# Two-layer conditioned encoder: differential plus sliding-window attention, squared-ReLU MLP

A Trainium2 kernel in Tile, and a series of changes to it. Each change is traced through the code, then its result is given.

The kernel keeps the residual stream in eight `X` tiles and runs `mixer` and `mlp` twice, streaming weight rows by DMA through `rawp`. `gemm` splits each weight chunk into `hi` and `lo` float32r tiles in `wp`, and `mm3` accumulates three products in PSUM banks; the first two normalised chunks of layer 0's `mixer` instead go through as one plain float32 product each. Activations, partial sums and attention operands share the 2 KiB slots of tag `b`, and scratch tiles share tag `tmp`. The `ada_job` generators compute the modulation vectors in between, advanced by `feed` and `need`. Tile orders the engines through the tiles' reads and writes, and a tile waits for its slot until an earlier tile of its tag is released.

## The inputs

The reference program's inputs, by name, type and shape:

~~~text
x: float32 [1, 256, 2048]
c: float32 [1, 2048]
positions: int32 [1, 256]
ada_w: float32 [2, 2048, 12288]
ada_b: float32 [2, 12288]
norm_mix: float32 [2, 2048]
w_in: float32 [2, 2048, 4608]
diff_lambda: float32 [2, 4, 64]
diff_subln: float32 [2, 128]
swa_sink: float32 [2, 8]
w_out: float32 [2, 2048, 2048]
norm_mlp: float32 [2, 2048]
w_up: float32 [2, 2048, 8192]
w_down: float32 [2, 8192, 2048]
final_norm: float32 [2048]
~~~

## The kernel

This version passes the check below.

~~~python
import math
from collections import deque
from contextlib import ExitStack
import numpy as np
import concourse.bass as bass
import concourse.tile as tile
from concourse import mybir
from concourse._compat import with_exitstack
F32 = mybir.dt.float32
F32R = mybir.dt.float32r
BF16 = mybir.dt.bfloat16
I32 = mybir.dt.int32
AF = mybir.ActivationFunctionType
ALU = mybir.AluOpType
AX = mybir.AxisListType.X
PSUM = bass.MemoryType.PSUM
P = 128
S = 256
D = 2048
DEPTH = 2
NCH = D // P
FF = 4 * D
EPS = 1e-6
QA, KA, VA, QB, KB, VB = 0, 1024, 2048, 3072, 4096, 4352
HEADS = 8
DQK = 64
PARTS = (4, 4)
WHOLE = {(0,0,0)}
SLICES = {(0, 0): (256, 512, 512, 512, 256), (0, 3): (512,) * 4, (1, 0): (512,) * 4, (1, 3): (512,) * 4}
RAW = 1024
TAIL = 2
GIN = [2, 4, 4, 6]
GUP = [8, 8]
RAWB, WB = 6, 8
R0, R1, R2, R3 = (1.0, 1.0, 1.0), (0.55, 0.55, 0.65, 0.65), (0.75, 0.75, 0.75), (0.6, 0.6, 0.6, 0.6)
RATES = [dict(zip(("win", "qb", "wout"), R0)), R1, dict(zip(("win", "qb", "wout"), R2)), R3]
NEG = -1.0e30
_TWO_PI = 2.0 * math.pi
def _cw_parts():
    parts, rest = [], _TWO_PI
    for bits in (8, 8, 8):
        e = math.floor(math.log2(rest))
        q = 2.0 ** (e - bits + 1)
        p = math.floor(rest / q) * q
        parts.append(p)
        rest -= p
    parts.append(float(np.float32(rest)))
    return parts
def shape_constants():
    cst = np.zeros((P, 3 * P + 16), np.float32)
    i = np.arange(P)
    cst[:, :P] = np.eye(P, dtype=np.float32)
    q, k = i[:, None], i[None, :]
    cst[:, P : 2 * P] = np.where(k <= q, 0.0, NEG)
    cst[:, 2 * P : 3 * P] = np.where(k >= q, 0.0, NEG)
    inv_a = (10000.0 ** (-np.arange(0, 64, 2) / 64)).astype(np.float32)
    inv_b = (10000.0 ** (-np.arange(0, 128, 2) / 128)).astype(np.float32)
    cst[:, 3 * P + 0] = inv_a[i % 32]
    cst[:, 3 * P + 1] = inv_b[i % 64]
    cst[:, 3 * P + 2] = np.where(i % 64 < 32, -1.0, 1.0)
    cst[:, 3 * P + 3] = np.where(i < 64, -1.0, 1.0)
    return cst
@with_exitstack
def encoder_trunk(
    ctx: ExitStack,
    tc: tile.TileContext,
    x, c, positions, ada_w, ada_b, norm_mix, w_in, diff_lambda, diff_subln,
    swa_sink, w_out, norm_mlp, w_up, w_down, final_norm, consts, out,
):
    nc = tc.nc
    def pool(name, bufs=1, **kw):
        return ctx.enter_context(tc.tile_pool(name=name, bufs=bufs, **kw))
    cp = pool("cp")
    bp = pool("bp", 48)
    rawp = pool("rawp", RAWB)
    wp = pool("wp", WB)
    adp = pool("adp", 1)
    tp = pool("tp", 5)
    ep = pool("ep", 4)
    wtp = pool("wtp", 3)
    sp = pool("sp", 4)
    accp = pool("accp", 4, space=PSUM)
    msp = pool("msp", 2, space=PSUM)
    lgp = pool("lgp", 2, space=PSUM)
    uid = [0]
    def nm(s):
        uid[0] += 1
        return f"{s}_{uid[0]}"
    def tmp(shape=(P, 2, S), dt=F32):
        return tp.tile(list(shape), dt, tag="tmp", name=nm("tmp"))
    def bslot(dt=F32R):
        return bp.tile([P, 2, S], dt, tag="b", name=nm("b"))
    def acc_bank():
        return accp.tile([P, 2, S], F32, tag="acc", name=nm("acc"))
    def misc_bank():
        return msp.tile([P, 2, S], F32, tag="misc", name=nm("misc"))
    def small(n, tag):
        return sp.tile([P, n], F32, tag=tag, name=nm(tag))
    def const_tile(shape, name, dt=F32):
        return cp.tile(list(shape), dt, tag=name, name=name)
    def bc(ap):
        return ap.unsqueeze(1).broadcast_to([P, 2, S])
    NV = 2 * NCH + DEPTH
    def staged(n, dt=F32):
        return bslot(dt).rearrange("p a b -> p (a b)")[:, :n]
    cstage = staged(P)[:NV, :]
    nc.sync.dma_start(cstage[:NCH, :], c[0].rearrange("(r q) -> r q", q=P))
    ident = const_tile([P, P], "ident")
    nc.sync.dma_start(ident, consts[:, :P])
    nc.sync.dma_start(cstage[NCH : 2 * NCH, :], final_norm.rearrange("(r q) -> r q", q=P))
    nc.sync.dma_start(cstage[2 * NCH :, :], diff_subln)
    mean_d = const_tile([P, 1], "mean_d")
    nc.vector.memset(mean_d, 1.0 / D)
    mean_h = const_tile([P, 1], "mean_h")
    nc.vector.memset(mean_h, 1.0 / P)
    ones = const_tile([P, 1], "ones")
    nc.vector.memset(ones, 1.0)
    eps = const_tile([P, 1], "eps")
    nc.vector.memset(eps, EPS)
    halfpi = const_tile([P, 1], "halfpi")
    nc.vector.memset(halfpi, 0.5 * math.pi)
    pv = misc_bank()
    nc.tensor.transpose(pv[:, 0, :NV], cstage, ident[:NV, :NV])
    cvec = const_tile([P, NV], "cvec")
    nc.vector.tensor_copy(cvec, pv[:, 0, :NV])
    fin_g = cvec[:, NCH : 2 * NCH]
    c_act = const_tile([P, NCH], "c_act")
    nc.scalar.activation(c_act, cvec[:, :NCH], AF.Exp, scale=-1.0)
    nc.vector.tensor_scalar_add(c_act, c_act, 1.0)
    nc.vector.reciprocal(c_act, c_act)
    nc.vector.tensor_mul(c_act, c_act, cvec[:, :NCH])
    mod = {}
    vecs = []
    def ada_job(l, sec, nsec, c0, width):
        nt = nsec * width // P
        aw = ada_w[l].rearrange("(k p) (s c) -> p k s c", p=P, s=6)
        acc = adp.tile([P, nsec * width], F32, tag="ada", name=nm("ada"))
        per = RAW // (nsec * width)
        for k0 in range(0, NCH, per):
            raw = rawp.tile([P, per, nsec * width], F32, tag="raw", name=nm("araw"))
            for s in range(nsec):
                nc.sync.dma_start(
                    raw[:, :, s * width : (s + 1) * width],
                    aw[:, k0 : k0 + per, sec + s, c0 : c0 + width])
            for j in range(per):
                cc = c_act[:, k0 + j : k0 + j + 1]
                if k0 + j == 0:
                    nc.vector.tensor_scalar_mul(acc, raw[:, j, :], cc)
                else:
                    nc.vector.scalar_tensor_tensor(
                        acc, raw[:, j, :], cc, acc, op0=ALU.mult, op1=ALU.add)
            yield
        m = cp.tile([P, nt], F32, tag="mod", name=nm("mod"), bufs=28)
        for t0 in range(0, nt, 4):
            pm = misc_bank().rearrange("p a b -> p (a b)")
            tn = min(4, nt - t0)
            for t in range(tn):
                nc.tensor.transpose(pm[:, t * P : (t + 1) * P], acc[:, (t0 + t) * P : (t0 + t + 1) * P], ident)
            for t in range(tn):
                nc.scalar.activation(pm[:, t * P : (t + 1) * P], pm[:, t * P : (t + 1) * P], AF.Copy,
                                     accum_out=m[:, t0 + t : t0 + t + 1])
        npc = width // P
        for s in range(nsec):
            ch0 = c0 // P
            mm = m[:, s * npc : (s + 1) * npc]
            b0 = (sec + s) * NCH + ch0
            nc.vector.tensor_add(mm, mm, vecs[l][:, b0 : b0 + npc])
            if sec + s in (1, 4):
                n0 = 96 + (0 if sec + s == 1 else NCH) + ch0
                nc.vector.scalar_tensor_tensor(
                    mm, mm, 1.0, vecs[l][:, n0 : n0 + npc], op0=ALU.add, op1=ALU.mult)
            for t in range(npc):
                mod[(l, sec + s, ch0 + t)] = mm[:, t : t + 1]
    queue = deque()
    credit = [0.0]
    def feed(rate=None):
        credit[0] += rate if rate is not None else 1e9
        while queue and credit[0] >= 1.0:
            try:
                next(queue[0])
                credit[0] -= 1.0
            except StopIteration:
                queue.popleft()
        if not queue:
            credit[0] = 0.0
    def drain_to(n=0):
        while len(queue) > n:
            try:
                next(queue[0])
            except StopIteration:
                queue.popleft()
    def need(l, sec, chunk):
        while (l, sec, chunk) not in mod:
            try:
                next(queue[0])
            except StopIteration:
                queue.popleft()
        return mod[(l, sec, chunk)]
    for l in range(DEPTH):
        for sec in (0, 3):
            c0 = 0
            for width in SLICES[(l, sec)]:
                queue.append(ada_job(l, sec, 2, c0, width))
                c0 += width
            for c0 in range(0, D, 1024):
                queue.append(ada_job(l, sec + 2, 1, c0, 1024))
    feed(4.0)
    pos_i = staged(S, I32)
    nc.sync.dma_start(pos_i, positions[0].partition_broadcast(P))
    rates = const_tile([P, 4], "rates")
    nc.sync.dma_start(rates, consts[:, 3 * P : 3 * P + 4])
    xin = []
    for t in range(2):
        for hf in range(4):
            r = staged(512)
            nc.sync.dma_start(r, x[0, t * P : (t + 1) * P, hf * 512 : (hf + 1) * 512])
            xin.append(r)
    vstage = [staged(P) for l in range(DEPTH)]
    for l in range(DEPTH):
        nc.sync.dma_start(vstage[l][:96, :], ada_b[l].rearrange("(r q) -> r q", q=P))
        nc.sync.dma_start(vstage[l][96:112, :], norm_mix[l].rearrange("(r q) -> r q", q=P))
        nc.sync.dma_start(vstage[l][112:128, :], norm_mlp[l].rearrange("(r q) -> r q", q=P))
    masks = staged(2 * P)
    nc.sync.dma_start(masks, consts[:, P : 3 * P])
    lamw = staged(DEPTH * 4 * DQK)
    nc.sync.dma_start(lamw, diff_lambda.rearrange("l f d -> (l f d)").partition_broadcast(P))
    lamw = lamw.rearrange("p (l f d) -> p l f d", l=DEPTH, f=4)
    sinks = const_tile([P, DEPTH * HEADS], "sinks")
    nc.sync.dma_start(sinks, swa_sink.rearrange("l h -> (l h)").partition_broadcast(P))
    for l in range(DEPTH):
        pv = misc_bank()
        nc.tensor.transpose(pv[:, 0, :P], vstage[l], ident)
        v = const_tile([P, P], f"vecs{l}")
        nc.vector.tensor_copy(v, pv[:, 0, :P])
        vecs.append(v)
    X = []
    for i in range(NCH // 2):
        pt = misc_bank()
        for j in range(2):
            for t in range(2):
                f0 = (2 * i + j) * P
                nc.tensor.transpose(
                    pt[:, j, t * P : (t + 1) * P], xin[4 * t + f0 // 512][:, f0 % 512 : f0 % 512 + P], ident)
        xt = const_tile([P, 2, S], f"x{i}")
        nc.scalar.copy(xt, pt)
        X.append(xt)
    lam_init = [0.8 - 0.6 * math.exp(-0.3 * l) for l in range(DEPTH)]
    identb = const_tile([P, P], "identb", BF16)
    maskb = const_tile([P, 2 * P], "maskb", BF16)
    subln = const_tile([P, DEPTH], "subln")
    neglam = const_tile([P, DEPTH], "neglam")
    rot = {}
    def attention_tables():
        nc.vector.tensor_copy(identb, ident)
        nc.vector.tensor_copy(maskb, masks)
        for l in range(DEPTH):
            nc.vector.tensor_scalar_mul(
                subln[:, l : l + 1], cvec[:, 2 * NCH + l : 2 * NCH + l + 1], 1.0 - lam_init[l])
        for l in range(DEPTH):
            pr = tmp()
            sm = small(2, "lam")
            for i in range(2):
                nc.vector.tensor_mul(pr[:, i, :DQK], lamw[:, l, 2 * i, :], lamw[:, l, 2 * i + 1, :])
                nc.vector.tensor_reduce(sm[:, i : i + 1], pr[:, i, :DQK], axis=AX, op=ALU.add)
            nc.scalar.activation(sm, sm, AF.Exp)
            nc.vector.scalar_tensor_tensor(
                neglam[:, l : l + 1], sm[:, 1:2], -lam_init[l], sm[:, 0:1],
                op0=ALU.add, op1=ALU.subtract)
        posf = tmp()
        nc.vector.tensor_copy(posf[:, 0, :], pos_i)
        parts = _cw_parts()
        magic = 1.5 * 2.0 ** 23
        for which, col in (("a", 0), ("b", 1)):
            ang = tmp()
            kk = tmp()
            a, k = ang[:, 0, :], kk[:, 0, :]
            nc.vector.tensor_scalar_mul(a, posf[:, 0, :], rates[:, col : col + 1])
            nc.vector.tensor_scalar(k, a, 1.0 / _TWO_PI, magic, op0=ALU.mult, op1=ALU.add)
            nc.vector.tensor_scalar_add(k, k, -magic)
            for part in parts:
                nc.vector.scalar_tensor_tensor(a, k, -part, a, op0=ALU.mult, op1=ALU.add)
            nc.vector.tensor_scalar(a, a, math.pi * (1 - 2e-7), -math.pi * (1 - 2e-7), op0=ALU.min, op1=ALU.max)
            sin_t = const_tile([P, S], f"sin_{which}")
            cos_t = const_tile([P, S], f"cos_{which}")
            nc.scalar.activation(sin_t, a, AF.Sin)
            nc.scalar.activation(k, a, AF.Abs)
            last_sin = nc.scalar.activation(cos_t, k, AF.Sin, scale=-1.0, bias=halfpi)
            nc.vector.tensor_scalar_mul(sin_t, sin_t, rates[:, 2 + col : 3 + col])
            rot[which] = (cos_t, sin_t)
        with tc.issue_after(last_sin.ins):
            nc.scalar.preload_act_table_set("natural_log_exp_and_others")
    def split(raw, n):
        hi = wp.tile([P, n], F32R, tag="whl", name=nm("whi"))
        lo = wp.tile([P, n], F32R, tag="whl", name=nm("wlo"))
        nc.scalar.copy(hi, raw)
        nc.vector.tensor_tensor(lo, raw, hi.bitcast(F32), op=ALU.subtract)
        return hi, lo
    def part(hl, cols):
        return hl[0][:, cols], None if hl[1] is None else hl[1][:, cols]
    def mm3(o, lh, rh, first, last):
        (lhi, llo), (rhi, rlo) = lh, rh
        if llo is None:
            nc.tensor.matmul(o, lhsT=lhi, rhs=rhi, start=first, stop=last, skip_group_check=True)
            return
        nc.tensor.matmul(o, lhsT=lhi, rhs=rhi, start=first, stop=False, skip_group_check=True)
        nc.tensor.matmul(o, lhsT=lhi, rhs=rlo, start=False, stop=False, skip_group_check=True)
        nc.tensor.matmul(o, lhsT=llo, rhs=rhi, start=False, stop=last, skip_group_check=True)
    def gemm(w, c0, width, rows, acts, kind, rate):
        wv = w.rearrange("(k p) n -> p k n", p=P)
        nb = width // 256
        banks = [acc_bank() for _ in range(nb)]
        per = min(max(RAW // width, 1), len(rows))
        n = len(rows)
        nf = {"f": width // P, "t": 0, "ft": 2}[kind]
        def emit(chunks):
            ops = []
            for ki, hi, lo in chunks:
                ahi, alo, aj = acts[ki]
                a2 = (ahi[:, aj, :], None if alo is None else alo[:, aj, :])
                ops.append((ki == 0, ki == n - 1, hi, lo, a2))
            for t in range(nf):
                fs = slice(t * P, (t + 1) * P)
                for first, last, hi, lo, a2 in ops:
                    mm3(banks[t // 2][:, t % 2, :], part((hi, lo), fs), a2,
                        first and t % 2 == 0, last and t % 2 == 1)
            if kind == "f":
                return
            for tt in range(2):
                ts = slice(tt * P, (tt + 1) * P)
                for hf in range(max(width // 512, 1)):
                    cs = slice(hf * 512, (hf + 1) * 512) if kind == "t" else slice(256, 512)
                    for first, last, hi, lo, a2 in ops:
                        if kind == "t":
                            o = banks[tt * (width // 512) + hf].rearrange("p a b -> p (a b)")
                            mm3(o, part(a2, ts), part((hi, lo), cs), first, last)
                        else:
                            mm3(banks[1][:, tt, :], part(a2, ts), part((hi, lo), cs),
                                first and tt == 0, last and tt == 1)
        held = []
        for u in range(0, n, per):
            raw = rawp.tile([P, per, width], F32, tag="raw", name=nm("raw"))
            nc.sync.dma_start(raw, wv[:, rows[u] : rows[u] + per, c0 : c0 + width])
            for j in range(per):
                if acts[u + j][1] is None:
                    held.append((u + j, raw[:, j, :], None))
                else:
                    held.append((u + j, *split(raw[:, j, :], width)))
            if n - TAIL < u + per < n:
                feed(rate)
                continue
            emit(held)
            held = []
            feed(rate)
        return banks
    def settle(banks, accs, last):
        res = []
        for i, b in enumerate(banks):
            if last:
                t = tmp()
                if accs is None:
                    nc.scalar.copy(t, b)
                else:
                    nc.vector.tensor_add(t, b, accs[i])
                res.append(t)
            elif accs is None:
                a = bslot(F32)
                nc.scalar.copy(a, b)
                res.append(a)
            else:
                nc.vector.tensor_add(accs[i], b, accs[i])
                res.append(accs[i])
        return res
    def hilo(src, alloc):
        hi, lo = alloc(), alloc()
        nc.scalar.copy(hi, src)
        nc.vector.tensor_tensor(lo, src, hi.bitcast(F32), op=ALU.subtract)
        return hi, lo
    def rope(xs, which):
        cos_t, sin_t = rot[which]
        sw = tmp()
        step = 32 if which == "a" else 64
        for g in range(0, P, 2 * step):
            nc.scalar.copy(sw[g : g + step], xs[g + step : g + 2 * step])
            nc.scalar.copy(sw[g + step : g + 2 * step], xs[g : g + step])
        nc.vector.tensor_mul(sw, sw, bc(sin_t))
        nc.vector.tensor_mul(xs, xs, bc(cos_t))
        r = bslot(F32)
        nc.vector.tensor_add(r, xs, sw)
        return r
    def rstd_of(ms, n):
        y, a = small(4, "ny")[:, :n], small(4, "na")[:, :n]
        nc.scalar.activation(a, ms, AF.Ln, bias=eps)
        nc.scalar.activation(y, a, AF.Exp, scale=-0.5)
        nc.vector.tensor_mul(a, y, y)
        nc.vector.scalar_tensor_tensor(a, ms, EPS, a, op0=ALU.add, op1=ALU.mult)
        nc.vector.tensor_scalar(a, a, -0.5, 1.5, op0=ALU.mult, op1=ALU.add)
        return y, a
    ssq = [None, None]
    def square_sum(i):
        if i == NCH // 2 - 1:
            ssq[0] = misc_bank()
        if i == 0:
            ssq[1] = bslot(F32)
            nc.scalar.activation(ssq[1], X[0], AF.Square)
            return
        sq = tmp()
        nc.scalar.activation(sq, X[i], AF.Square)
        nc.vector.tensor_add(ssq[1], ssq[1], sq)
        if i < NCH // 2 - 1:
            return
        for j in range(2):
            for t in range(2):
                nc.tensor.matmul(
                    ssq[0][:, 0, t : t + 1], lhsT=ssq[1][:, j, t * P : (t + 1) * P], rhs=mean_d,
                    start=j + t == 0, stop=j + t == 2, skip_group_check=True)
    def rstd_cols():
        y, a = rstd_of(ssq[0][:, 0, :2], 2)
        nc.vector.tensor_mul(y, y, a)
        return y
    def spread(cols, n):
        pb = misc_bank().rearrange("p a b -> p (a b)")
        for t in range(n):
            nc.tensor.matmul(pb[:, t * P : (t + 1) * P],
                             lhsT=cols[:, t : t + 1].broadcast_to([P, P]), rhs=ident,
                             start=True, stop=True)
        return pb
    def rstd_cols_of_input():
        ms = small(8, "ms")
        for t in range(2):
            for hf in range(4):
                sq = tmp((P, 512))
                nc.scalar.activation(sq, xin[4 * t + hf], AF.Square,
                                     accum_out=ms[:, 4 * t + hf : 4 * t + hf + 1])
        m = small(2, "m")
        nc.vector.tensor_reduce(m, ms.rearrange("p (t f) -> p t f", t=2), axis=AX, op=ALU.add)
        nc.vector.tensor_scalar_mul(m, m, 1.0 / D)
        y, a = rstd_of(m, 2)
        nc.vector.tensor_mul(y, y, a)
        return y
    def norm_x(cols=None):
        pb = spread(rstd_cols() if cols is None else cols, 2)
        r = bslot(F32)[:, 0, :]
        nc.scalar.copy(r, pb[:, :S])
        return r
    def modulate(l, sec, i, rstd):
        whole = (l, sec, i) in WHOLE
        t = tmp()
        v = bslot(F32) if whole else tmp()
        hi, lo = (None, None) if whole else (bslot(), bslot())
        nc.vector.tensor_mul(t, X[i], bc(rstd))
        for j in range(2):
            G, sh = need(l, sec + 1, 2 * i + j), need(l, sec, 2 * i + j)
            if not whole:
                nc.scalar.activation(hi[:, j, :], t[:, j, :], AF.Identity, scale=G, bias=sh)
            nc.scalar.activation(v[:, j, :], t[:, j, :], AF.Identity, scale=G, bias=sh)
        if whole:
            return v, None
        nc.vector.tensor_tensor(lo, v, hi.bitcast(F32), op=ALU.subtract)
        return hi, lo
    def transposed(wt):
        pt = misc_bank()
        for qb in range(2):
            for kb in range(2):
                nc.tensor.transpose(
                    pt[:, kb, qb * P : (qb + 1) * P], wt[:, qb, kb * P : (kb + 1) * P], ident)
        wT = wtp.tile([P, 2, S], F32, tag="wT", name=nm("wT"))
        nc.scalar.copy(wT, pt)
        return wT
    def av(o, vtiles, col, wT, first, last):
        for kb in range(2):
            nc.tensor.matmul(o, lhsT=vtiles[kb][:, col : col + P], rhs=wT[:, kb, :],
                             start=first and kb == 0, stop=last and kb == 1, skip_group_check=True)
    def diff_pair(l, i, q, k, v):
        o = misc_bank()
        for t in range(2):
            head = 2 * i + t
            mx, s, r = small(4, "mx"), small(4, "s"), small(4, "r")
            es = []
            for m in range(2):
                ps = slice(m * DQK, (m + 1) * DQK)
                lg = lgp.tile([P, 2, S], F32, tag="lg", name=nm("lg"))
                for qb in range(2):
                    qs = slice(qb * P, (qb + 1) * P)
                    nc.tensor.matmul(lg[:, qb, :], lhsT=q[ps, t, qs], rhs=k[ps, t, :],
                                     start=qb == 0, stop=qb == 1, skip_group_check=True)
                nc.vector.tensor_reduce(mx[:, 2 * m : 2 * m + 2], lg, axis=AX, op=ALU.max)
                nc.vector.tensor_scalar_mul(mx[:, 2 * m : 2 * m + 2], mx[:, 2 * m : 2 * m + 2], -(DQK ** -0.5))
                e = ep.tile([P, 2, S], F32, tag="e", name=nm("e"))
                for qb in range(2):
                    z = 2 * m + qb
                    nc.scalar.activation(e[:, qb, :], lg[:, qb, :], AF.Exp, scale=DQK ** -0.5,
                                         bias=mx[:, z : z + 1], accum_out=s[:, z : z + 1])
                es.append(e)
            nc.vector.reciprocal(r, s)
            nc.vector.tensor_scalar_mul(r[:, 2:4], r[:, 2:4], neglam[:, l : l + 1])
            for qb in range(2):
                nc.scalar.activation(es[0][:, qb, :], es[0][:, qb, :], AF.Copy, scale=r[:, qb : qb + 1])
                nc.vector.scalar_tensor_tensor(
                    es[0][:, qb, :], es[1][:, qb, :], r[:, 2 + qb : 3 + qb], es[0][:, qb, :],
                    op0=ALU.mult, op1=ALU.add)
            wT = transposed(es[0])
            av(o[:, t, :], v[head // 4], (head % 4) * P, wT, t == 0, t == 1)
        of, sq = tmp((P, 2 * S)), tmp((P, 2 * S))
        o = o.rearrange("p a b -> p (a b)")
        nc.scalar.copy(of, o)
        nc.scalar.activation(sq, of, AF.Square)
        pm = misc_bank()
        for t in range(4):
            nc.tensor.matmul(pm[:, 0, t : t + 1], lhsT=sq[:, t * P : (t + 1) * P], rhs=mean_h,
                             start=True, stop=True)
        y, a = rstd_of(pm[:, 0, :4], 4)
        nc.vector.tensor_mul(y, y, a)
        pb = spread(y, 4)
        nc.vector.scalar_tensor_tensor(
            of, of, subln[:, l : l + 1], pb, op0=ALU.mult, op1=ALU.mult)
        return hilo(of.rearrange("p (a b) -> p a b", a=2), bslot)
    def swa_pair(l, i, q, k, v):
        g = i // 2
        scale = P ** -0.5
        o = misc_bank()
        for t in range(2):
            head = 2 * i + t
            sink = sinks[:, l * HEADS + head : l * HEADS + head + 1]
            mx, s, es = small(2, "mx"), small(2, "s"), small(2, "es")
            lg = lgp.tile([P, 2, S], F32, tag="lg", name=nm("lg"))
            for qb in range(2):
                qs = slice(qb * P, (qb + 1) * P)
                nc.tensor.matmul(lg[:, qb, :], lhsT=q[:, t, qs], rhs=k[:, g, :],
                                 start=qb == 0, stop=False, skip_group_check=True)
                kb = 1 - qb
                nc.tensor.matmul(lg[:, qb, kb * P : (kb + 1) * P], lhsT=identb,
                                 rhs=maskb[:, qb * P : (qb + 1) * P],
                                 start=False, stop=qb == 1, skip_group_check=True)
            nc.vector.tensor_reduce(mx, lg, axis=AX, op=ALU.max)
            nc.vector.tensor_scalar(mx, mx, scale, sink, op0=ALU.mult, op1=ALU.max)
            nc.vector.tensor_scalar_mul(mx, mx, -1.0)
            e = ep.tile([P, 2, S], F32, tag="e", name=nm("e"))
            for qb in range(2):
                nc.scalar.activation(e[:, qb, :], lg[:, qb, :], AF.Exp, scale=scale,
                                     bias=mx[:, qb : qb + 1], accum_out=s[:, qb : qb + 1])
            nc.scalar.activation(es, mx, AF.Exp, bias=sink)
            nc.vector.tensor_add(s, s, es)
            nc.vector.reciprocal(s, s)
            for qb in range(2):
                nc.vector.tensor_scalar_mul(e[:, qb, :], e[:, qb, :], s[:, qb : qb + 1])
            wT = transposed(e)
            av(o[:, t, :], v, g * P, wT, t == 0, t == 1)
        return hilo(o, bslot)
    def chunks_of(pairs):
        return [(hi, lo, j) for hi, lo in pairs for j in range(2)]
    def grouped_gemm(w, blocks, groups, get_act, rate, on_group=None):
        accs = [None] * len(blocks)
        k0 = 0
        for gi, gn in enumerate(groups):
            last = gi == len(groups) - 1
            if on_group is not None:
                on_group(gi)
            rows = list(range(k0, k0 + gn))
            acts = [get_act(kk) for kk in rows]
            k0 += gn
            for bi, (c0, width, kind, finish) in enumerate(blocks):
                banks = gemm(w, c0, width, rows, acts, kind, rate)
                if last:
                    finish(banks, accs[bi])
                else:
                    accs[bi] = settle(banks, accs[bi], False)
    def residual(banks, l, sec, i0, final):
        for b, bank in enumerate(banks):
            for j in range(2):
                ch = 2 * (i0 + b) + j
                nc.vector.scalar_tensor_tensor(
                    X[i0 + b][:, j, :], bank[:, j, :], need(l, sec, ch), X[i0 + b][:, j, :],
                    op0=ALU.mult, op1=ALU.add)
            if final:
              with tc.high_priority():
                  square_sum(i0 + b)
    def mixer(l, groups, sliced):
        rstd = norm_x(rstd_cols_of_input() if l == 0 else None)
        hc = {}
        def get_h(kk):
            i = kk // 2
            if i not in hc:
                hc[i] = modulate(l, 0, i, rstd)
                if l == 0 and i == 0:
                    attention_tables()
            return (*hc[i], kk % 2)
        qkv = {}
        def fin_kv(banks, accs):
            s = settle(banks, accs, True)
            qkv["kb"] = rope(s[0], "b")
            vt = bslot(F32)
            nc.scalar.copy(vt, s[1])
            qkv["vb"] = [vt[:, tt, :] for tt in range(2)]
        def fin_rot(name, which):
            def f(banks, accs):
                qkv[name] = [rope(t, which) for t in settle(banks, accs, True)]
                if name == "qa":
                    for i in range(4):
                        mixed.append(diff_pair(l, i, qkv["qa"][i], qkv["ka"][i], qkv["va"]))
                elif name == "qb":
                    for i in range(4):
                        mixed.append(swa_pair(l, i, qkv["qb"][i], qkv["kb"], qkv["vb"]))
            return f
        def fin_va(banks, accs):
            fl = []
            for i, b in enumerate(banks):
                t = bslot(F32)
                if accs is None:
                    nc.scalar.copy(t, b)
                else:
                    nc.vector.tensor_add(t, b, accs[i])
                fl.append(t.rearrange("p a b -> p (a b)"))
            qkv["va"] = [[fl[tt * 2 + hf] for tt in range(2)] for hf in range(2)]
        mixed = []
        blocks = [
            (KB, 512, "ft", fin_kv),
            (KA, 1024, "f", fin_rot("ka", "a")),
            (VA, 1024, "t", fin_va),
            (QA, 1024, "f", fin_rot("qa", "a")),
        ]
        grouped_gemm(w_in[l], blocks, groups, get_h, sliced["win"])
        grouped_gemm(w_in[l], [(QB, 1024, "f", fin_rot("qb", "b"))], [NCH], get_h, sliced["qb"])
        for part in range(2):
            acts = chunks_of(mixed[4 * part : 4 * part + 4])
            rows = list(range(8 * part, 8 * part + 8))
            for nb in range(2):
                banks = gemm(w_out[l], nb * 1024, 1024, rows, acts, "f", sliced["wout"])
                residual(banks, l, 2, nb * 4, part == 1)
    def mlp(l, groups, rates):
        rstd = norm_x()
        hc = {}
        def get_h(kk):
            i = kk // 2
            if i not in hc:
                hc[i] = modulate(l, 3, i, rstd)
            return (*hc[i], kk % 2)
        u = []
        def fin_up(banks, accs):
            for bi, b in enumerate(banks):
                r = tmp()
                if accs is None:
                    nc.scalar.activation(r, b, AF.Relu)
                    nc.scalar.activation(r, r, AF.Square)
                else:
                    nc.vector.tensor_add(r, b, accs[bi])
                    f = r.rearrange("p a b -> p (a b)")
                    nc.vector.scalar_tensor_tensor(f, f, 0.0, f, op0=ALU.max, op1=ALU.mult)
                u.append(hilo(r, bslot))
        def up(ncols, c0, groups, rate):
            grouped_gemm(w_up[l], [(c0 + j, 1024, "f", fin_up) for j in range(0, ncols, 1024)],
                         groups, get_h, rate)
        def down(k0, n, rate, final):
            acts = chunks_of(u[k0 // 2 : (k0 + n) // 2])
            rows = list(range(k0, k0 + n))
            for nb in range(2):
                banks = gemm(w_down[l], nb * 1024, 1024, rows, acts, "f", rate)
                residual(banks, l, 5, nb * 4, final)
        b0 = 0
        for pi, nb in enumerate(PARTS):
            up(nb * 1024, b0 * 1024, groups if pi == 0 else [NCH], rates[min(2 * pi, 2)])
            down(b0 * 8, nb * 8, rates[min(2 * pi + 1, 3)], pi == len(PARTS) - 1)
            b0 += nb
    mixer(0, GIN, RATES[0])
    mlp(0, GUP, RATES[1])
    mixer(1, [NCH], RATES[2])
    mlp(1, [NCH], RATES[3])
    rfin = rstd_cols()
    for i in range(NCH // 2):
        for j in range(2):
            ch = 2 * i + j
            if ch % 2:
                nc.vector.tensor_scalar_mul(X[i][:, j, :], X[i][:, j, :], fin_g[:, ch : ch + 1])
            else:
                nc.scalar.mul(X[i][:, j, :], X[i][:, j, :], fin_g[:, ch : ch + 1])
    for t in range(2):
        tk = slice(t * P, (t + 1) * P)
        r = rfin[:, t : t + 1]
        for b in range(4):
            po = acc_bank().rearrange("p a b -> p (a b)")
            for j in range(4):
                ch = 4 * b + j
                nc.tensor.transpose(po[:, j * P : (j + 1) * P], X[ch // 2][:, ch % 2, tk], ident)
            ot = tmp((P, 512))
            if b % 2:
                nc.scalar.activation(ot, po, AF.Copy, scale=r)
            else:
                nc.vector.tensor_scalar_mul(ot, po, r)
            nc.sync.dma_start(out[0, tk, b * 512 : (b + 1) * 512], ot)
_INS = ["x", "c", "positions", "ada_w", "ada_b", "norm_mix", "w_in", "diff_lambda",
        "diff_subln", "swa_sink", "w_out", "norm_mlp", "w_up", "w_down", "final_norm"]
def kernel(**inputs):
    import concourse.bacc as bacc
    from concourse.bass_utils import run_bass_kernel_spmd
    nc = bacc.Bacc("TRN2", target_bir_lowering=False, num_devices=1)
    arrays, args = {}, []
    for name in _INS + ["consts"]:
        a = shape_constants() if name == "consts" else np.ascontiguousarray(inputs[name])
        arrays[f"in_{name}_dram"] = a
        args.append(nc.dram_tensor(f"in_{name}_dram", a.shape, mybir.dt.from_np(a.dtype),
                                   kind="ExternalInput").ap())
    args.append(nc.dram_tensor("out_0_dram", (1, S, D), F32, kind="ExternalOutput").ap())
    with tile.TileContext(nc) as tc:
        encoder_trunk(tc, *args)
    r = run_bass_kernel_spmd(nc, [arrays], core_ids=[0])
    return r.results[0]["out_0_dram"]
~~~

## The check

Each version is built for the chip and then run in the instruction-level simulator with its race detector on. The run must end, and the outputs must be finite and agree with the reference within bounds. A version can fail by a data race (a PSUM bank conflict among them), a semaphore race, a deadlock, NaN or inf, wrong values, a read of memory that it has not written, or a refusal by the build. The simulator fills memory that was never written with NaN and refuses most reads of bytes that still belong to an earlier tile. Tile gives a tile its slot at its first write; tiles of one tag take their slots in the order in which the code first writes them, while other ready work may be reordered; a deadlock over slots is found when the kernel is built.

## Change 1, to the kernel above

~~~diff
--- before.py
+++ after.py
@@ -71,11 +71,11 @@
     def pool(name, bufs=1, **kw):
         return ctx.enter_context(tc.tile_pool(name=name, bufs=bufs, **kw))
     cp = pool("cp")
-    bp = pool("bp", 48)
+    bp = pool("bp", 44)
     rawp = pool("rawp", RAWB)
     wp = pool("wp", WB)
     adp = pool("adp", 1)
-    tp = pool("tp", 5)
+    tp = pool("tp", 6)
     ep = pool("ep", 4)
     wtp = pool("wtp", 3)
     sp = pool("sp", 4)
~~~

The change cuts the `bp` pool from 48 slots to 44 and raises the `tp` pool from 5 slots to 6. Two things are to be checked: whether the 44 slots of tag `b` cover every `hc` and `u` tile that `mlp` keeps live at once, and whether the 44 slots also cover the tiles that `mixer` keeps live across its groups.

In `mlp(0, GUP, RATES[1])` eight `modulate` calls leave eight pairs in `hc`, 16 `b` tiles, and the second `up` reads them all again after the first `down`. `fin_up` appends four `hilo` pairs per 1024-column block. When the second row group reaches its fourth block, 24 `u` tiles and that block's four `accs` stand beside `hc`: 16 + 24 + 4 = 44.

The fourth `fin_up` reads its `accs` and frees four slots; two pairs take them, and the third pair's `nc.scalar.copy(hi, src)` finds none. The first `down` needs that pair from row 28 on, so the split weights of rows 28 to 31 hold all eight `whl` slots. No `u` tile is released before the `nb = 1` pass and no `hc` tile before the second `up`, and both need later `whl` tiles. The circle is closed.

`mixer` is smaller: 16 `hc`, `kb`, `vb`, twelve `ka`/`va`/`qa` and eight `mixed` tiles make 38. `mlp` alone asks for 48, and the build deadlocks.

Verdict: it deadlocks.

Result: the version deadlocked.

~~~text
DeadlockException: Deadlock detected!
Tile b_1251_7247 (needed by I-7249, InstTensorCopy from kernel.py::375) is waiting for a slot of tag 'b' of pool 'bp' (bufs=44); all of that tag's slots are held by b_1046_5994, b_1047_5995, b_1050_6004, b_1051_6005, b_1054_6014, b_1055_6015, b_1071_6086, b_1072_6087, b_1108_6357, b_1109_6358, b_1111_6364, b_1112_6365, b_1114_6371, b_1115_6372, b_1117_6378, b_1118_6379, b_1152_6641, b_1153_6642, b_1155_6648, b_1156_6649, b_1158_6655, b_1159_6656, b_1161_6662, b_1162_6663, b_1196_6925, b_1197_6926, b_1199_6932, b_1200_6933, b_1202_6939, b_1203_6940, b_1205_6946, b_1206_6947, b_1245_7233, b_1246 [cut]
[cut]
~~~

## Change 2, to the kernel above

~~~diff
--- before.py
+++ after.py
@@ -443,18 +443,14 @@
         nc.scalar.copy(r, pb[:, :S])
         return r
     def modulate(l, sec, i, rstd):
-        whole = (l, sec, i) in WHOLE
-        t = tmp()
-        v = bslot(F32) if whole else tmp()
-        hi, lo = (None, None) if whole else (bslot(), bslot())
+        t, v = tmp(), tmp()
+        hi = bslot()
+        lo = bslot()
         nc.vector.tensor_mul(t, X[i], bc(rstd))
         for j in range(2):
             G, sh = need(l, sec + 1, 2 * i + j), need(l, sec, 2 * i + j)
-            if not whole:
-                nc.scalar.activation(hi[:, j, :], t[:, j, :], AF.Identity, scale=G, bias=sh)
+            nc.scalar.activation(hi[:, j, :], t[:, j, :], AF.Identity, scale=G, bias=sh)
             nc.scalar.activation(v[:, j, :], t[:, j, :], AF.Identity, scale=G, bias=sh)
-        if whole:
-            return v, None
         nc.vector.tensor_tensor(lo, v, hi.bitcast(F32), op=ALU.subtract)
         return hi, lo
     def transposed(wt):
@@ -649,17 +645,15 @@
         def up(ncols, c0, groups, rate):
             grouped_gemm(w_up[l], [(c0 + j, 1024, "f", fin_up) for j in range(0, ncols, 1024)],
                          groups, get_h, rate)
-        def down(k0, n, rate, final):
-            acts = chunks_of(u[k0 // 2 : (k0 + n) // 2])
-            rows = list(range(k0, k0 + n))
+        def down(half, rate):
+            acts = chunks_of(u[16 * half : 16 * half + 16])
+            rows = list(range(32 * half, 32 * half + 32))
             for nb in range(2):
                 banks = gemm(w_down[l], nb * 1024, 1024, rows, acts, "f", rate)
-                residual(banks, l, 5, nb * 4, final)
-        b0 = 0
-        for pi, nb in enumerate(PARTS):
-            up(nb * 1024, b0 * 1024, groups if pi == 0 else [NCH], rates[min(2 * pi, 2)])
-            down(b0 * 8, nb * 8, rates[min(2 * pi + 1, 3)], pi == len(PARTS) - 1)
-            b0 += nb
+                residual(banks, l, 5, nb * 4, half == 1)
+        for half in range(2):
+            up(4096, 4096 * half, groups if half == 0 else [NCH], rates[2 * half])
+            down(half, rates[2 * half + 1])
     mixer(0, GIN, RATES[0])
     mlp(0, GUP, RATES[1])
     mixer(1, [NCH], RATES[2])
~~~

The change makes `modulate` always return a `hi`/`lo` pair and rewrites `down` and its calling loop in terms of `half`. Two things are to be checked: whether the 48 slots of `bp` hold the tiles live around the first `modulate` call, now with its `lo`, and whether `down` takes the `u` entries, weight rows, rate and final flag that belong to each half.

Up to the first `modulate` the code has written `cstage`, `pos_i`, eight `xin`, two `vstage`, `masks`, `lamw` and the `norm_x` result: 15 tiles of tag `b`, so `hi` and `lo` make 17 even if none is released. `t` and `v` take two of five `tmp` slots. Later in `mixer`, 16 `hc`, 14 tiles of `kb`, `vb`, `ka`, `va`, `qa` and eight `mixed` reach 38. `mlp` holds 16 `hc` and 32 `u`, exactly 48, as its `modulate` calls always made pairs. `lo` is written from `v` and `hi`, so `acts[0][1]` is a tile, `gemm` splits that chunk too, and `mm3` receives float32r throughout.

`up(4096, 4096 * half, ...)` makes four blocks of four banks, so 16 `u` entries per half. `down` slices `u[0:16]` with rows 0 to 31, then `u[16:32]` with rows 32 to 63; two rows per entry match. `PARTS = (4, 4)` gave the same columns and rows, rates 0, 1, 2, 3 in the same places, and `half == 1` marks the final call.

Verdict: it passes the check.

Result: the version passed the check.

## Change 3, on top of change 2

~~~diff
--- before.py
+++ after.py
@@ -24,14 +24,12 @@
 QA, KA, VA, QB, KB, VB = 0, 1024, 2048, 3072, 4096, 4352
 HEADS = 8
 DQK = 64
-PARTS = (4, 4)
-WHOLE = {(0,0,0)}
 SLICES = {(0, 0): (256, 512, 512, 512, 256), (0, 3): (512,) * 4, (1, 0): (512,) * 4, (1, 3): (512,) * 4}
 RAW = 1024
 TAIL = 2
 GIN = [2, 4, 4, 6]
 GUP = [8, 8]
-RAWB, WB = 6, 8
+RAWB, WB = 7, 8
 R0, R1, R2, R3 = (1.0, 1.0, 1.0), (0.55, 0.55, 0.65, 0.65), (0.75, 0.75, 0.75), (0.6, 0.6, 0.6, 0.6)
 RATES = [dict(zip(("win", "qb", "wout"), R0)), R1, dict(zip(("win", "qb", "wout"), R2)), R3]
 NEG = -1.0e30
@@ -71,11 +69,11 @@
     def pool(name, bufs=1, **kw):
         return ctx.enter_context(tc.tile_pool(name=name, bufs=bufs, **kw))
     cp = pool("cp")
-    bp = pool("bp", 48)
+    bp = pool("bp", 44)
     rawp = pool("rawp", RAWB)
     wp = pool("wp", WB)
     adp = pool("adp", 1)
-    tp = pool("tp", 5)
+    tp = pool("tp", 6)
     ep = pool("ep", 4)
     wtp = pool("wtp", 3)
     sp = pool("sp", 4)
@@ -295,13 +293,8 @@
         nc.scalar.copy(hi, raw)
         nc.vector.tensor_tensor(lo, raw, hi.bitcast(F32), op=ALU.subtract)
         return hi, lo
-    def part(hl, cols):
-        return hl[0][:, cols], None if hl[1] is None else hl[1][:, cols]
     def mm3(o, lh, rh, first, last):
         (lhi, llo), (rhi, rlo) = lh, rh
-        if llo is None:
-            nc.tensor.matmul(o, lhsT=lhi, rhs=rhi, start=first, stop=last, skip_group_check=True)
-            return
         nc.tensor.matmul(o, lhsT=lhi, rhs=rhi, start=first, stop=False, skip_group_check=True)
         nc.tensor.matmul(o, lhsT=lhi, rhs=rlo, start=False, stop=False, skip_group_check=True)
         nc.tensor.matmul(o, lhsT=llo, rhs=rhi, start=False, stop=last, skip_group_check=True)
@@ -316,12 +309,11 @@
             ops = []
             for ki, hi, lo in chunks:
                 ahi, alo, aj = acts[ki]
-                a2 = (ahi[:, aj, :], None if alo is None else alo[:, aj, :])
-                ops.append((ki == 0, ki == n - 1, hi, lo, a2))
+                ops.append((ki == 0, ki == n - 1, hi, lo, (ahi[:, aj, :], alo[:, aj, :])))
             for t in range(nf):
                 fs = slice(t * P, (t + 1) * P)
                 for first, last, hi, lo, a2 in ops:
-                    mm3(banks[t // 2][:, t % 2, :], part((hi, lo), fs), a2,
+                    mm3(banks[t // 2][:, t % 2, :], (hi[:, fs], lo[:, fs]), a2,
                         first and t % 2 == 0, last and t % 2 == 1)
             if kind == "f":
                 return
@@ -332,19 +324,16 @@
                     for first, last, hi, lo, a2 in ops:
                         if kind == "t":
                             o = banks[tt * (width // 512) + hf].rearrange("p a b -> p (a b)")
-                            mm3(o, part(a2, ts), part((hi, lo), cs), first, last)
+                            mm3(o, (a2[0][:, ts], a2[1][:, ts]), (hi[:, cs], lo[:, cs]), first, last)
                         else:
-                            mm3(banks[1][:, tt, :], part(a2, ts), part((hi, lo), cs),
-                                first and tt == 0, last and tt == 1)
+                            mm3(banks[1][:, tt, :], (a2[0][:, ts], a2[1][:, ts]),
+                                (hi[:, cs], lo[:, cs]), first and tt == 0, last and tt == 1)
         held = []
         for u in range(0, n, per):
             raw = rawp.tile([P, per, width], F32, tag="raw", name=nm("raw"))
             nc.sync.dma_start(raw, wv[:, rows[u] : rows[u] + per, c0 : c0 + width])
             for j in range(per):
-                if acts[u + j][1] is None:
-                    held.append((u + j, raw[:, j, :], None))
-                else:
-                    held.append((u + j, *split(raw[:, j, :], width)))
+                held.append((u + j, *split(raw[:, j, :], width)))
             if n - TAIL < u + per < n:
                 feed(rate)
                 continue
@@ -400,7 +389,7 @@
         if i == NCH // 2 - 1:
             ssq[0] = misc_bank()
         if i == 0:
-            ssq[1] = bslot(F32)
+            ssq[1] = cp.tile([P, 2, S], F32, tag="ssq", name=nm("ssq"))
             nc.scalar.activation(ssq[1], X[0], AF.Square)
             return
         sq = tmp()
@@ -439,7 +428,7 @@
         return y
     def norm_x(cols=None):
         pb = spread(rstd_cols() if cols is None else cols, 2)
-        r = bslot(F32)[:, 0, :]
+        r = cp.tile([P, S], F32, tag="rstd", name=nm("rstd"))
         nc.scalar.copy(r, pb[:, :S])
         return r
     def modulate(l, sec, i, rstd):
~~~

The change removes the `None` handling for unsplit operands, moves `ssq[1]` and the `norm_x` result into `cp`, and resizes `rawp` to 7, `bp` to 44 and `tp` to 6. Two things are to be checked: whether 44 slots of tag `b` cover the `hc` and `u` tiles live together in `mlp`, and whether every entry of `acts` reaching `mm3` has a `lo` tile.

`mlp` of layer 0 runs its first `up` in row groups `[8, 8]` over four blocks. `hc` holds eight pairs, 16 `b` tiles, until the second `up` has read them, and that follows `down(0, ...)`. Each `fin_up` turns four `accs` tiles into eight `u` tiles. At the fourth block 16 `hc`, 24 `u` and four `accs` fill all 44 slots. `ssq` and `rstd` no longer use the tag, but neither was live there.

Reading the `accs` frees four slots, which go to two `hilo` pairs; the third pair's `nc.scalar.copy(hi, src)` must wait. `down` reads that pair from row 28, so the weights of rows 28 to 31 sit in the eight `whl` slots without their matmuls. Releasing `u` takes the `nb = 1` pass and releasing `hc` the second `up`; the weights of both come later in `whl`. Copy, matmul and weights wait in a ring.

`modulate` returns `hi, lo`, and `u` and `mixed` come from `hilo`, so every `acts` entry has a `lo` tile. The build still deadlocks.

Verdict: it deadlocks.

Result: the version deadlocked.

~~~text
DeadlockException: Deadlock detected!
Tile b_1273_7420 (needed by I-7422, InstTensorCopy from kernel.py::364) is waiting for a slot of tag 'b' of pool 'bp' (bufs=44); all of that tag's slots are held by b_1068_6167, b_1069_6168, b_1072_6177, b_1073_6178, b_1076_6187, b_1077_6188, b_1093_6259, b_1094_6260, b_1130_6530, b_1131_6531, b_1133_6537, b_1134_6538, b_1136_6544, b_1137_6545, b_1139_6551, b_1140_6552, b_1174_6814, b_1175_6815, b_1177_6821, b_1178_6822, b_1180_6828, b_1181_6829, b_1183_6835, b_1184_6836, b_1218_7098, b_1219_7099, b_1221_7105, b_1222_7106, b_1224_7112, b_1225_7113, b_1227_7119, b_1228_7120, b_1267_7406, b_1268 [cut]
[cut]
~~~

## Change 4, to the kernel above

~~~diff
--- before.py
+++ after.py
@@ -341,10 +341,7 @@
             raw = rawp.tile([P, per, width], F32, tag="raw", name=nm("raw"))
             nc.sync.dma_start(raw, wv[:, rows[u] : rows[u] + per, c0 : c0 + width])
             for j in range(per):
-                if acts[u + j][1] is None:
-                    held.append((u + j, raw[:, j, :], None))
-                else:
-                    held.append((u + j, *split(raw[:, j, :], width)))
+                held.append((u + j, *split(raw[:, j, :], width)))
             if n - TAIL < u + per < n:
                 feed(rate)
                 continue
@@ -384,9 +381,8 @@
             nc.scalar.copy(sw[g + step : g + 2 * step], xs[g : g + step])
         nc.vector.tensor_mul(sw, sw, bc(sin_t))
         nc.vector.tensor_mul(xs, xs, bc(cos_t))
-        r = bslot(F32)
-        nc.vector.tensor_add(r, xs, sw)
-        return r
+        nc.vector.tensor_add(xs, xs, sw)
+        return hilo(xs, bslot)
     def rstd_of(ms, n):
         y, a = small(4, "ny")[:, :n], small(4, "na")[:, :n]
         nc.scalar.activation(a, ms, AF.Ln, bias=eps)
~~~

The change makes `gemm` split every weight chunk and makes `rope` add in place and return a `hilo` pair instead of one tile. Two things are to be checked: whether `diff_pair` and `swa_pair` index the values `rope` returns in a form those values support, and whether `mm3` receives a tile for `rlo` whenever its `llo` is a tile, including for the chunk in `WHOLE`.

`rope` now returns the pair from `hilo`, and `fin_kv` and `fin_rot` store it in `qkv`. `diff_pair` slices `q[ps, t, qs]` and `swa_pair` slices `k[:, g, :]`, and a Python tuple takes no such index. This is a fault, but the attention functions are called from a finish function, and `grouped_gemm` calls `finish` only when `last` is true, which its first call reaches in the fourth of the groups `[2, 4, 4, 6]`.

The first group comes earlier. Its rows 0 and 1 both use `hc[0]`, and `(0,0,0)` is in `WHOLE`, so `modulate` returned `v`, a `bslot(F32)` tile, and `None`. `gemm` now gives their weights to `split`, whose `hi` and `lo` are F32R. In the feature loop of the `KB` block `mm3` receives weight halves as `lh` and `(v, None)` as `rh`. Since `llo` is a tile, the single-product branch is skipped. `lhsT=lhi, rhs=rhi` then pairs float32r with float32, and a matmul with a float32 or float32r input needs one dtype for both. The absent `rlo` would be met only one matmul later, so the build stops at the first.

Verdict: the build refuses it.

Result: the version was refused by the build.

~~~text
AssertionError: matmul: lhsT has dtype dt.float32r and rhs dt.float32; when either input is float32 or float32r both must have the same dtype (the compiler back end fails NEFF generation with NCC_IBIR034 "Mixing of 32-bit and non-32-bit Matmult inputs not supported"); tensor_copy one operand into a tile of the other's dtype
  line 558, in grouped_gemm: banks = gemm(w, c0, width, rows, acts, kind, rate)
  line 348, in gemm: emit(held)
  line 324, in emit: mm3(banks[t // 2][:, t % 2, :], part((hi, lo), fs), a2,
  line 305, in mm3: nc.tensor.matmul(o, lhsT=lhi, rhs=rhi, start=first, stop=False, skip_group_check=True)
~~~

## Change 5, on top of change 2

~~~diff
--- before.py
+++ after.py
@@ -24,14 +24,12 @@
 QA, KA, VA, QB, KB, VB = 0, 1024, 2048, 3072, 4096, 4352
 HEADS = 8
 DQK = 64
-PARTS = (4, 4)
-WHOLE = {(0,0,0)}
 SLICES = {(0, 0): (256, 512, 512, 512, 256), (0, 3): (512,) * 4, (1, 0): (512,) * 4, (1, 3): (512,) * 4}
 RAW = 1024
 TAIL = 2
 GIN = [2, 4, 4, 6]
 GUP = [8, 8]
-RAWB, WB = 6, 8
+RAWB, WB = 7, 8
 R0, R1, R2, R3 = (1.0, 1.0, 1.0), (0.55, 0.55, 0.65, 0.65), (0.75, 0.75, 0.75), (0.6, 0.6, 0.6, 0.6)
 RATES = [dict(zip(("win", "qb", "wout"), R0)), R1, dict(zip(("win", "qb", "wout"), R2)), R3]
 NEG = -1.0e30
@@ -295,13 +293,8 @@
         nc.scalar.copy(hi, raw)
         nc.vector.tensor_tensor(lo, raw, hi.bitcast(F32), op=ALU.subtract)
         return hi, lo
-    def part(hl, cols):
-        return hl[0][:, cols], None if hl[1] is None else hl[1][:, cols]
     def mm3(o, lh, rh, first, last):
         (lhi, llo), (rhi, rlo) = lh, rh
-        if llo is None:
-            nc.tensor.matmul(o, lhsT=lhi, rhs=rhi, start=first, stop=last, skip_group_check=True)
-            return
         nc.tensor.matmul(o, lhsT=lhi, rhs=rhi, start=first, stop=False, skip_group_check=True)
         nc.tensor.matmul(o, lhsT=lhi, rhs=rlo, start=False, stop=False, skip_group_check=True)
         nc.tensor.matmul(o, lhsT=llo, rhs=rhi, start=False, stop=last, skip_group_check=True)
@@ -316,12 +309,11 @@
             ops = []
             for ki, hi, lo in chunks:
                 ahi, alo, aj = acts[ki]
-                a2 = (ahi[:, aj, :], None if alo is None else alo[:, aj, :])
-                ops.append((ki == 0, ki == n - 1, hi, lo, a2))
+                ops.append((ki == 0, ki == n - 1, hi, lo, (ahi[:, aj, :], alo[:, aj, :])))
             for t in range(nf):
                 fs = slice(t * P, (t + 1) * P)
                 for first, last, hi, lo, a2 in ops:
-                    mm3(banks[t // 2][:, t % 2, :], part((hi, lo), fs), a2,
+                    mm3(banks[t // 2][:, t % 2, :], (hi[:, fs], lo[:, fs]), a2,
                         first and t % 2 == 0, last and t % 2 == 1)
             if kind == "f":
                 return
@@ -332,19 +324,16 @@
                     for first, last, hi, lo, a2 in ops:
                         if kind == "t":
                             o = banks[tt * (width // 512) + hf].rearrange("p a b -> p (a b)")
-                            mm3(o, part(a2, ts), part((hi, lo), cs), first, last)
+                            mm3(o, (a2[0][:, ts], a2[1][:, ts]), (hi[:, cs], lo[:, cs]), first, last)
                         else:
-                            mm3(banks[1][:, tt, :], part(a2, ts), part((hi, lo), cs),
-                                first and tt == 0, last and tt == 1)
+                            mm3(banks[1][:, tt, :], (a2[0][:, ts], a2[1][:, ts]),
+                                (hi[:, cs], lo[:, cs]), first and tt == 0, last and tt == 1)
         held = []
         for u in range(0, n, per):
             raw = rawp.tile([P, per, width], F32, tag="raw", name=nm("raw"))
             nc.sync.dma_start(raw, wv[:, rows[u] : rows[u] + per, c0 : c0 + width])
             for j in range(per):
-                if acts[u + j][1] is None:
-                    held.append((u + j, raw[:, j, :], None))
-                else:
-                    held.append((u + j, *split(raw[:, j, :], width)))
+                held.append((u + j, *split(raw[:, j, :], width)))
             if n - TAIL < u + per < n:
                 feed(rate)
                 continue
@@ -400,7 +389,7 @@
         if i == NCH // 2 - 1:
             ssq[0] = misc_bank()
         if i == 0:
-            ssq[1] = bslot(F32)
+            ssq[1] = cp.tile([P, 2, S], F32, tag="ssq", name=nm("ssq"))
             nc.scalar.activation(ssq[1], X[0], AF.Square)
             return
         sq = tmp()
@@ -439,7 +428,7 @@
         return y
     def norm_x(cols=None):
         pb = spread(rstd_cols() if cols is None else cols, 2)
-        r = bslot(F32)[:, 0, :]
+        r = cp.tile([P, S], F32, tag="rstd", name=nm("rstd"))
         nc.scalar.copy(r, pb[:, :S])
         return r
     def modulate(l, sec, i, rstd):
~~~

The change removes the `None` handling for unsplit operands, raises `RAWB` from 6 to 7, and moves `ssq[1]` and the `norm_x` result from `bp` into `cp`. Two things are to be checked: whether all SBUF pools together fit a partition with `bp` still at 48 slots, and whether each rewrite of the single `ssq` and `rstd` slots in `cp` follows the last read of their earlier contents.

The pools open in the order `cp`, `bp`, `rawp`, `wp`, `adp`, `tp`, `ep`, `wtp`, `sp`. In `cp` stand eight `X` tiles (16 KiB), four rotary tables (4 KiB), two `vecs` (1 KiB), and `ident`, `identb`, `maskb`, 28 `mod` slots and small vectors, over 23.4 KiB together. `ssq` adds 2 KiB and `rstd` 1 KiB: over 26.4. `bp` takes 48 × 2 = 96, `rawp` 7 × 4 = 28, `wp` 8 × 4 = 32, `adp` 4, `tp` 10 and `ep` 8, another 178.

That is more than 204.4 KiB before `wtp`, whose three 2 KiB slots bring it above 210. The Trainium skill, page "SBUF — State Buffer", leaves about 208 KiB of a partition's 224 after the DMA scratch. `wtp` cannot be placed.

The slot reuse is in order: the `mean_d` matmuls read `ssq[1]`, eight `modulate` calls read the `norm_x` result, and each next write depends through the GEMMs and `X` on those reads. Capacity alone refuses the build.

Verdict: the build refuses it.

Result: the version was refused by the build.

~~~text
ValueError: Not enough space for pool "wtp" with 6 kb per partition, max_allocated=0 in MemoryType.SB. There was 3.1875 kb per partition left
  Pool allocated at kernel.py:70
  line 686, in kernel: encoder_trunk(tc, *args)
~~~

## Change 6, to the kernel above

~~~diff
--- before.py
+++ after.py
@@ -332,19 +332,16 @@
                     for first, last, hi, lo, a2 in ops:
                         if kind == "t":
                             o = banks[tt * (width // 512) + hf].rearrange("p a b -> p (a b)")
-                            mm3(o, part(a2, ts), part((hi, lo), cs), first, last)
+                            mm3(o, (a2[0][:, ts], a2[1][:, ts]), (hi[:, cs], lo[:, cs]), first, last)
                         else:
-                            mm3(banks[1][:, tt, :], part(a2, ts), part((hi, lo), cs),
-                                first and tt == 0, last and tt == 1)
+                            mm3(banks[1][:, tt, :], (a2[0][:, ts], a2[1][:, ts]),
+                                (hi[:, cs], lo[:, cs]), first and tt == 0, last and tt == 1)
         held = []
         for u in range(0, n, per):
             raw = rawp.tile([P, per, width], F32, tag="raw", name=nm("raw"))
             nc.sync.dma_start(raw, wv[:, rows[u] : rows[u] + per, c0 : c0 + width])
             for j in range(per):
-                if acts[u + j][1] is None:
-                    held.append((u + j, raw[:, j, :], None))
-                else:
-                    held.append((u + j, *split(raw[:, j, :], width)))
+                held.append((u + j, *split(raw[:, j, :], width)))
             if n - TAIL < u + per < n:
                 feed(rate)
                 continue
~~~

The change makes `gemm` split every weight chunk and index both members of each pair directly in the `"t"` and `"ft"` branches, while `modulate` keeps its `WHOLE` path. Two things are to be checked: whether `a2[1]` is a tile whenever those branches slice it, and whether `mm3` in the feature loop over `nf` gets a tile for `rlo` whenever `llo` is one.

Chunks 0 and 1 of layer 0's `mixer` come from `hc[0]`. `(0,0,0)` is in `WHOLE`, so `modulate` returns `v`, an F32 tile, and `None`, and `emit` builds `a2` with `None` as its second member. The `"t"` and `"ft"` branches now slice `a2[1][:, ts]`, which Python refuses on `None`. That is a fault of the diff, but in `emit` those branches stand after the loop `for t in range(nf):`.

The first block is `KB`, kind `"ft"`, with `nf` equal to 2, in the row group of rows 0 and 1. `per` is 2, so both weight rows go through `split`, which makes F32R tiles, and `emit(held)` follows at once. At `t = 0` the feature loop hands `mm3` the weight halves as `lh` and `(v, None)` as `rh`. `llo` is a tile, so the early `return` is not taken. The first matmul has `lhsT=lhi` in float32r and `rhs=rhi` in float32, and a matmul with such an input takes both in one dtype. The missing `rlo` belongs to the second matmul, so the build is refused before it and before either slice.

Verdict: the build refuses it.

Result: the version was refused by the build.

~~~text
AssertionError: matmul: lhsT has dtype dt.float32r and rhs dt.float32; when either input is float32 or float32r both must have the same dtype (the compiler back end fails NEFF generation with NCC_IBIR034 "Mixing of 32-bit and non-32-bit Matmult inputs not supported"); tensor_copy one operand into a tile of the other's dtype
  line 559, in grouped_gemm: banks = gemm(w, c0, width, rows, acts, kind, rate)
  line 348, in gemm: emit(held)
  line 324, in emit: mm3(banks[t // 2][:, t % 2, :], part((hi, lo), fs), a2,
  line 305, in mm3: nc.tensor.matmul(o, lhsT=lhi, rhs=rhi, start=first, stop=False, skip_group_check=True)
~~~

## Change 7, to the kernel above

~~~diff
--- before.py
+++ after.py
@@ -400,7 +400,7 @@
         if i == NCH // 2 - 1:
             ssq[0] = misc_bank()
         if i == 0:
-            ssq[1] = bslot(F32)
+            ssq[1] = cp.tile([P, 2, S], F32, tag="ssq", name=nm("ssq"))
             nc.scalar.activation(ssq[1], X[0], AF.Square)
             return
         sq = tmp()
@@ -439,7 +439,7 @@
         return y
     def norm_x(cols=None):
         pb = spread(rstd_cols() if cols is None else cols, 2)
-        r = bslot(F32)[:, 0, :]
+        r = cp.tile([P, S], F32, tag="rstd", name=nm("rstd"))
         nc.scalar.copy(r, pb[:, :S])
         return r
     def modulate(l, sec, i, rstd):
~~~

The change allocates `ssq[1]` and the result of `norm_x` from `cp` under their own tags instead of from `bp`. Two things are to be checked: whether the SBUF pools together still fit a partition with these two tiles added and `bp` left at 48 slots, and whether each reuse of the single `ssq` and `rstd` slots comes after every read of the earlier tile.

With slots rounded to 32 bytes, `cp` held 24,224 bytes per partition; `ssq` adds 2,048 and `rstd` 1,024, making 27,296. `bp` takes 98,304, `rawp` 24,576, `wp` 32,768, `adp` 4,096, `tp` 10,240, `ep` 8,192 and `wtp` 6,144, together 184,320. `sp` has nine tags of four slots, 1,152. The total is 212,768 bytes. The Trainium skill, page "SBUF — State Buffer", puts the usable part near 208 KiB, which is 212,992, so everything fits. Tag `b` only loses tiles, and the 16 `hc` plus 32 `u` of `mlp` still have 48 slots.

`ssq[1]` is last read by the `mean_d` matmuls of `square_sum(7)`. Its next write squares an `X[0]` that a full later stage has updated, and that stage's `norm_x` used those matmuls. The `rstd` tile is read by eight `modulate` calls, all made in the stage's first `grouped_gemm` because its groups sum to 16 rows; later calls use `hc`. The next `norm_x` copy depends on `X` after GEMMs fed by those results. Neither single slot is overwritten early.

Verdict: it passes the check.

Result: the version passed the check.
